# A change to a kernel

A Trainium2 kernel in Tile. Each change is traced through the code before it is run; then its result is given, and at the end why.

## The inputs

From the reference program:

~~~python
D_MODEL = 1024
BATCH = 1
SEQ = 512
DEPTH = 1
HEAD_DIM = 64
D_PLE = 256
A_WIDTH = D_MODEL // 2
A_HEADS = A_WIDTH // HEAD_DIM
MOBA_BLOCK = 256
MOBA_TOPK = 3
Q_BLOCK = 128
REL_BUCKETS = 32
REL_MAX_DIST = 128
B_WIDTH = D_MODEL // 4
POOL_WINDOWS = (2, 4, 8, 16)
B_GROUPS = len(POOL_WINDOWS)
B_GROUP = B_WIDTH // B_GROUPS
C_WIDTH = D_MODEL // 4
C_HEADS = C_WIDTH // HEAD_DIM
SGU_CHUNK = 128
D_MIX = A_WIDTH + B_WIDTH + C_WIDTH
IN_WIDTHS = (A_WIDTH,) * 4 + (B_WIDTH,) * 2 + (C_WIDTH,) * 3
D_IN = sum(IN_WIDTHS)
EPS = 1e-6
NEG = -1e30
kernel_name = "hybrid_moba_pool_sgu_trunk"
_drawn_inputs = setup_inputs
def setup_inputs(seed: int = 0) -> dict:
    key = jax.random.key(seed)
    ks = jax.random.split(key, 14)
    f32 = jnp.float32
    T = SGU_CHUNK
    return {
        'x': jax.random.normal(ks[0], (BATCH, SEQ, D_MODEL), f32),
        'p': jax.random.normal(ks[1], (DEPTH, BATCH, SEQ, D_PLE), f32),
        'norm_g': 1.0 + 0.1 * jax.random.normal(ks[2], (DEPTH, D_MODEL), f32),
        'w_in': jax.random.normal(ks[3], (DEPTH, D_MODEL, D_IN), f32) * D_MODEL ** -0.5,
        'w_out': jax.random.normal(ks[4], (DEPTH, D_MIX, D_MODEL), f32) * D_MIX ** -0.5,
        'rel_bias': 0.5 * jax.random.normal(ks[5], (REL_BUCKETS, A_HEADS), f32),
        'pool_w': jax.random.normal(ks[6], (DEPTH, B_GROUPS, B_GROUP, B_GROUP), f32) * B_GROUP ** -0.5,
        'pool_scale': 1.0 + 0.1 * jax.random.normal(ks[7], (DEPTH, B_WIDTH), f32),
        'sgu_w': jax.random.normal(ks[8], (DEPTH, C_HEADS, T, T), f32) * T ** -0.5,
        'sgu_b': 1.0 + 0.1 * jax.random.normal(ks[9], (DEPTH, C_HEADS, T), f32),
        'ple_w': jax.random.normal(ks[10], (DEPTH, D_PLE, D_MODEL), f32) * D_PLE ** -0.5,
        'ple_gate_w': jax.random.normal(ks[11], (DEPTH, D_MODEL, D_MODEL), f32) * D_MODEL ** -0.5,
        'final_g': 1.0 + 0.1 * jax.random.normal(ks[12], (D_MODEL,), f32),
    }
def setup_inputs(seed=0):
    import zlib
    import numpy as np
    out = dict(_drawn_inputs(seed))
    spreads = {}
    factors = {}
    for name, (base, spread) in spreads.items():
        noise = np.random.default_rng([zlib.crc32(name.encode()), seed]).standard_normal(out[name].shape)
        drawn = base * np.exp(spread * noise) if base else spread * noise
        out[name] = __import__('jax').numpy.asarray(drawn.astype(out[name].dtype))
    for name, factor in factors.items():
        out[name] = (out[name] * factor).astype(out[name].dtype)
    return out
~~~

## The kernel

This version passes the check below. Parts that the changes do not touch are left out, as marked.

~~~python
import math
from contextlib import ExitStack
import numpy as np
import concourse.bass as bass
import concourse.tile as tile
from concourse import mybir
from concourse.masks import make_identity
from concourse._compat import with_exitstack
F32 = mybir.dt.float32
F32R = mybir.dt.float32r
BF16 = mybir.dt.bfloat16
AF = mybir.ActivationFunctionType
ALU = mybir.AluOpType
P = 128
S = 512
D = 1024
NT = S // P
KD = D // P
HEADS = 8
HD = 64
DP = 256
EPS = 1e-6
BIG = 1e30
# ... lines 24 to 33 stand in the diff
    large = 16 + (np.log(nf / np.float32(16)) / np.float32(math.log(8.0)) * np.float32(16)).astype(np.int32)
    b = np.where(n < 16, n, np.minimum(large, 31))
    out = []
    for v in range(32):
        at = np.nonzero(b == v)[0]
        out.append((int(at[0]), int(at[-1])))
    return out
@with_exitstack
def trunk(ctx: ExitStack, tc: tile.TileContext, t: dict, out: bass.AP):
    nc = tc.nc
    pool = lambda name, **k: ctx.enter_context(tc.tile_pool(name=name, **k))
# ... lines 45 to 51 stand in the diff
    pa = pool("pa", bufs=5, space=bass.MemoryType.PSUM)
    ctx.enter_context(tc.manual_schedule())
    def f(ap):
        return ap.bitcast(F32)
    def bank(p, name):
        return p.tile([P, 512], F32, tag="mm" if p is pm else "at", name=name)
    def temp(name, dt=F32):
        return gen.tile([P, 512], dt, tag="t", name=name)
    def cut_into(hi, lo, raw):
        nc.scalar.activation(hi, raw, AF.Copy)
        nc.vector.tensor_tensor(lo, raw, f(hi), op=ALU.subtract)
    def three(ps, lh, ll, rh, rl, first, last):
        return [lambda: nc.tensor.matmul(ps, lh, rh, start=first, stop=False),
                lambda: nc.tensor.matmul(ps, lh, rl, start=False, stop=False),
                lambda: nc.tensor.matmul(ps, ll, rh, start=False, stop=last)]
    def go(mms, n=UNIT):
        for i, m in enumerate(mms):
            m()
            if i % n == n - 1:
                yield
    def run(mms):
        for m in mms:
            m()
    stream = ([t["wv"][c] for c in range(4)] + [t[n][m] for m in range(3) for n in ("wq", "wk")]
              + [t["wxb"][0], t["wq"][3], t["wk"][3], t["wxb"][1], t["wvc"][0], t["wvc"][1], t["wu"][0], t["wu"][1]]
              + [t["wg"][c] for c in GATES] + [t["wo"][m] for m in range(KD)] + [t["wpg"][e, c] for e in range(2) for c in range(4)])
    raws, parts, used = [], [], [0]
    def fetch(upto):
        while len(raws) < min(upto, len(stream)):
# ... lines 81 to 87 stand in the diff
            fetch(j + 1)
            if j >= len(stream) - 2:
                if not last_parts:
                    last_parts.extend(big.tile([P, 2, 1024], F32R, tag=n, name=f"last_{n}") for n in ("ph", "pl"))
# ... lines 92 to 104 stand in the diff
    pl_raw = [wp.tile([P, 1024], F32, tag="raw", name=f"raw_{n}") for n in ("pT", "plw0", "plw1")]
    for k in range(2):
        ks = slice(k * 512, (k + 1) * 512)
        nc.sync.dma_start(pl_raw[0][:, ks], t["pT"][:, ks])
        nc.sync.dma_start(pl_raw[1][:, ks], t["plw"][0][:, ks])
    nc.sync.dma_start(pl_raw[2], t["plw"][1])
    cols = const.tile([P, 10], F32, name="cols")
    nc.sync.dma_start(cols, t["cols"])
    relT = const.tile([HEADS, 32], F32, name="relT")
    nc.sync.dma_start(relT, t["relT"])
    xt = [big.tile([P, D], F32, tag="A", name=f"x_{j}", bufs=4) for j in range(4)]
    xk = [xt[k // 2][:, (k % 2) * 512:(k % 2 + 1) * 512] for k in range(KD)]
    for k in range(4):
        nc.sync.dma_start(xk[k], t["xT"][k])
    ident = const.tile([P, P], F32, name="ident")
    make_identity(nc, ident)
    flip = const.tile([P, P], F32, name="flip")
    nc.gpsimd.memset(flip, 0.0)
    nc.gpsimd.affine_select(flip, flip, pattern=[[1, P]], compare_op=ALU.not_equal, fill=1.0, base=-(P - 1), channel_multiplier=1)
    half = const.tile([P, 4], F32, name="half")
    nc.vector.memset(half, -0.5)
    ones = const.tile([P, 1], F32, name="ones")
    nc.vector.memset(ones, 1.0)
    warm = bank(pm, "ps_warm")
    zb = zero.bitcast(BF16)
    for _ in range(WARM):
        nc.tensor.matmul(warm, zb[:, :P], zb[:, :512], start=True, stop=True)
    tab = big.tile([HEADS, TW], F32, tag="ph", name="tab")
    nc.gpsimd.memset(tab, BIG)
    neg = const.tile([HEADS, 32], F32, name="neg")
    nc.gpsimd.tensor_scalar(neg, relT, -1.0, None, op0=ALU.mult)
    for b, (lo_d, hi_d) in enumerate(bucket_ranges()):
        n = hi_d - lo_d + 1
        a = 511 - hi_d
        nc.gpsimd.tensor_copy(tab[:, a:a + n], neg[:, b:b + 1].to_broadcast([HEADS, n]))
    tab_d = dram.tile([HEADS, TW], F32, name="tab_d")
    hth = big.tile([P, KD, S], F32R, tag="acth", name="hn_hi")
    htl = big.tile([P, KD, S], F32R, tag="actl", name="hn_lo")
    def gain(k):
        nc.scalar.activation(hth[:, k, :], xk[k], AF.Copy, scale=cols[:, k:k + 1])
        nc.vector.scalar_tensor_tensor(htl[:, k, :], xk[k], cols[:, k:k + 1], f(hth[:, k, :]), op0=ALU.mult, op1=ALU.subtract)
    pth, ptl = (wp.tile([P, 1024], F32R, tag=n, name=f"{n}_pT") for n in ("hi", "lo"))
    wh0, wl0 = (wp.tile([P, 1024], F32R, tag=n, name=f"{n}_plw0") for n in ("hi", "lo"))
    wh1, wl1 = (wp.tile([P, 1024], F32R, tag=n, name=f"{n}_plw1") for n in ("hi", "lo"))
    ple = [big.tile([P, D], F32, tag="ple", name=f"ple_{i}", bufs=4) for i in range(NT)]
    def ple_mm(ps, i, k, wh, wl):
        c = slice(k * 512 + i * P, k * 512 + (i + 1) * P)
        ks = slice(k * 512, (k + 1) * 512)
        run(three(ps, pth[:, c], ptl[:, c], wh[:, ks], wl[:, ks], k == 0, k == 1))
    ps0 = [bank(pa, f"ps_ple0{i}") for i in range(NT)]
    for k in range(2):
        ks = slice(k * 512, (k + 1) * 512)
        cut_into(pth[:, ks], ptl[:, ks], pl_raw[0][:, ks])
        cut_into(wh0[:, ks], wl0[:, ks], pl_raw[1][:, ks])
        for i in range(NT):
            ple_mm(ps0[i], i, k, wh0, wl0)
    fetch(1)
    for k in (4, 5):
        nc.sync.dma_start(xk[k], t["xT"][k])
    fetch(2)
    for k in (6, 7):
        nc.sync.dma_start(xk[k], t["xT"][k])
    cut_into(wh1, wl1, pl_raw[2])
    fetch(3)
    nc.sync.dma_start(tab_d, tab)
    gain(0)
    gain(1)
    for i in range(NT):
# ... lines 173 to 178 stand in the diff
    bias = []
    for h in range(HEADS):
        b_t = big.tile([P, 512], F32, tag="B", name=f"bias_{h}", bufs=8)
        nc.sync.dma_start(b_t, bass.AP(tensor=tab_d.tensor, offset=tab_d.offset + h * TW, ap=[[1, P], [1, 512]]))
        bias.append(b_t)
    for i in range(NT):
        ps = bank(pm, f"ps_ple1{i}")
        for k in range(2):
            ple_mm(ps, i, k, wh1, wl1)
        nc.scalar.activation(ple[i][:, 512:], ps, AF.Copy)
# ... lines 189 to 226 stand in the diff
        nc.scalar.activation(v4[:, :, 0::3, :], src, AF.Copy, scale=rstd[:, i:i + 1])
        for e in range(2):
# ... lines 229 to 234 stand in the diff
    for h in range(4):
        nc.sync.dma_start(sgb[(h % 2) * HD:(h % 2 + 1) * HD, h // 2, :],
                          bass.AP(tensor=t["sgb"].tensor, offset=t["sgb"].offset + h * P, ap=[[0, HD], [1, P]]))
    pw_raw = temp("pw_raw")[:, :256].rearrange("p (m q) -> p m q", m=2)
    nc.gpsimd.memset(pw_raw, 0.0)
    for g in range(4):
        r = slice((g % 2) * HD, (g % 2 + 1) * HD)
        nc.sync.dma_start(pw_raw[r, g // 2, r], t["pw"][g])
    inv = const.tile([P, 2], F32, name="inv")
    icnt = const.tile([P, 2, 16], F32, name="icnt")
    cnt = const.tile([P, 16], F32, name="cnt")
    nc.gpsimd.iota(cnt, pattern=[[1, 16]], base=1, channel_multiplier=0, allow_small_or_imprecise_dtypes=True)
    nc.gpsimd.affine_select(sg_raw.rearrange("p (h q) -> p h q", q=P), sg_raw.rearrange("p (h q) -> p h q", q=P),
                            pattern=[[0, 4], [1, P]], compare_op=ALU.is_ge, fill=0.0, base=0, channel_multiplier=-1)
    sgh = const.tile([P, 4 * P], F32R, name="sgh")
    sgl = const.tile([P, 4 * P], F32R, name="sgl")
    pwh = const.tile([P, 2, P], F32R, name="pwh")
    pwl = const.tile([P, 2, P], F32R, name="pwl")
    def prepare():
        cut_into(sgh, sgl, sg_raw)
        cut_into(pwh, pwl, pw_raw)
        for g, w in enumerate(WINDOWS):
            r = slice((g % 2) * HD, (g % 2 + 1) * HD)
# ... lines 258 to 264 stand in the diff
        mms = []
        for k in range(KD):
# ... lines 267 to 303 stand in the diff
        r = slice((h % 2) * HD, (h % 2 + 1) * HD)
        n = P * (i + 1)
        nn = max(n, 256)
        ps = bank(pa, f"ps_s{h}{i}")
        iq = slice(i * P, (i + 1) * P)
        nc.tensor.matmul(ps[:, :nn], qs[:, iq], kh[:, :nn], start=True, stop=False)
# ... lines 310 to 330 stand in the diff
        if i >= 2:
            nc.vector.tensor_tensor(st[:, 1:2], st[:, 1:2], st[:, 7:8], op=ALU.add)
        nc.vector.reciprocal(st[:, 2:3], st[:, 1:2])
        nc.vector.tensor_scalar(sc[:, :n], sc[:, :n], st[:, 2:3], None, op0=ALU.mult)
    def turn(h, i):
        if i == 0:
            heads[h] = [big.tile([P, NT, 512], F32R, tag=n, name=f"{n}_{h}") for n in ("ph", "pl")]
            for z in heads[h]:
                nc.gpsimd.memset(f(z[:, 3, 256:384]), 0.0)
        ph, pl = heads[h]
        n = i + 1
        ps = bank(pa, f"ps_t{h}{i}")
        for j in range(n):
# ... lines 344 to 350 stand in the diff
        if e == 0:
            yat[m] = temp(f"y_{m}")
        y = yat[m]
        ps = bank(pa, f"ps_o{h}")
        for j in range(NT):
            a = P * min(j, 2)
            lv = vst[j][:, h * P:(h + 1) * P]
            nc.tensor.matmul(ps[:, a:], lv, ph[:, j, a:], start=(j == 0), stop=False)
# ... lines 359 to 390 stand in the diff
            for k in range(KD):
                wh, wl = w[k // 4]
# ... lines 393 to 413 stand in the diff
            for a in range(2):
                vh, vl = vn[2 * half_ + a]
                c = slice(m * P, (m + 1) * P)
                w = slice(m * 256, (m + 1) * 256)
                run(three(ps[:, a * 256:(a + 1) * 256], vh[:, c], vl[:, c], sgh[:, w], sgl[:, w], True, True))
            p4 = ps.rearrange("p (a e q) -> p a e q", a=2, e=2)
            for e in range(2):
                r = slice(e * HD, (e + 1) * HD)
# ... lines 422 to 534 stand in the diff
        for z in range(2):
            nc.sync.dma_start(h_t[:, z * 512:(z + 1) * 512], t["xT"][2 * j + z])
            ht.append(h_t[:, z * 512:(z + 1) * 512])
    h2h = big.tile([P, KD, S], F32R, tag="acth", name="h_hi")
    h2l = big.tile([P, KD, S], F32R, tag="actl", name="h_lo")
    def part(m, ps, w, span):
        for c in span:
            cs = slice(c * P, (c + 1) * P)
            run(three(ps, w[0][:, cs], w[1][:, cs], yh[c], yl[c], c == GATES[0], c == GATES[-1]))
    def residual(m, ps):
        nc.vector.tensor_tensor(ht[m], ps, ht[m], op=ALU.add)
        cut_into(h2h[:, m, :], h2l[:, m, :], ht[m])
    w = take(2)
# ... lines 548 to 553 stand in the diff
    for m in range(2, KD):
# ... lines 555 to 560 stand in the diff
    def rows(i, e):
        tp = bank(pm, f"ps_hr{i}{e}")
        for k in range(4):
            nc.tensor.transpose(tp[:, k * P:(k + 1) * P], ht[4 * e + k][:, i * P:(i + 1) * P], ident)
        nc.scalar.activation(h2[i, e], tp, AF.Copy)
# ... lines 566 to 575 stand in the diff
        for k in (2 * c, 2 * c + 1):
# ... lines 577 to 582 stand in the diff
    nc.sync.dma_start(fg, bass.AP(tensor=t["fg"].tensor, offset=t["fg"].offset, ap=[[0, P], [1, D]]))
# ... lines 584 to 620 stand in the diff
        k = w.shape[0] // P
        v = w[:, c0:c1].reshape(k // kk, kk, P, c1 - c0)
        return v.transpose(0, 2, 1, 3).reshape(k // kk, P, kk * (c1 - c0))
    w = a["w_in"][0]
    col = lambda c: rows(w, c, c + P, KD)[0]
    o = {
        "xT": a["x"][0].T.reshape(KD, P, S),
        "pT": a["p"][0, 0].T.reshape(2, P, S).transpose(1, 0, 2).reshape(P, 2 * S),
        "plw": np.stack([rows(a["ple_w"][0], e * 512, (e + 1) * 512, 2)[0] for e in range(2)]),
        "wq": np.stack([col(m * P) for m in range(4)]),
        "wk": np.stack([col(512 + m * P) for m in range(4)]),
        "wv": rows(w, 1024, 1536, 2),
        "wg": np.stack([col(c) for c in (1536, 1664, 1792, 1920, 2304, 2432, 3072, 3200)]),
        "wxb": np.stack([col(2048 + m * P) for m in range(2)]),
        "wu": np.stack([col(2560 + m * P) for m in range(2)]),
        "wvc": rows(w, 2816, 3072, 4),
        "wo": np.stack([rows(a["w_out"][0], m * P, (m + 1) * P, KD)[0] for m in range(KD)]),
        "wpg": np.stack([rows(a["ple_gate_w"][0], e * 512, (e + 1) * 512, 2) for e in range(2)]),
        "relT": a["rel_bias"].T,
        "cols": np.concatenate([a["norm_g"][0].reshape(KD, P).T, a["pool_scale"][0].reshape(2, P).T], axis=1),
# ... lines 641 to 643 left out
        "fg": a["final_g"],
    }
    return {k: np.ascontiguousarray(v) for k, v in o.items()}
def kernel(**inputs):
    import concourse.bacc as _bacc
    from concourse.bass_utils import run_bass_kernel_spmd as _run
# ... lines 650 to 654 left out
    out = nc.dram_tensor("out_h", (S, D), F32, kind="ExternalOutput").ap()
# ... lines 656 to 658 left out
    return np.asarray(r.results[0]["out_h"]).reshape(1, S, D)
~~~

## The check

Each version is built for the chip and then run in the instruction-level simulator with its race detector on. The run must end, and the outputs must be finite and agree with the reference within bounds. A version can fail by a data race, a semaphore race, a deadlock, NaN or inf, wrong values, a read of memory that it has not written, or a refusal by the build. The simulator fills memory that was never written with NaN and refuses most reads of bytes that still belong to an earlier tile. Tile gives a tile its slot at its first write; tiles of one tag take their slots in the order in which the code first writes them, while other ready work may be reordered; a deadlock over slots is found when the kernel is built.

## Change 1, to the kernel above

~~~diff
--- before.py
+++ after.py
@@ -24,10 +24,12 @@
 WINDOWS = (2, 4, 8, 16)
 TW = 640
 GATES = (4, 5, 6, 7, 0, 1, 2, 3)
-UNIT = 8
-LAG = 3
+UNIT = 4
 WARM = 9
-POOL_WAIT = (2, 6)
+HELD = 6
+RATE = 1.12
+SS_AT = 2
+POOL_WAIT = (4, 12)
 def bucket_ranges():
     n = np.arange(0, S)
     nf = np.maximum(n, 1).astype(np.float32)
@@ -45,7 +47,7 @@
     const = pool("const", bufs=1)
     wp = pool("wp", bufs=3)
     big = pool("big", bufs=1)
-    gen = pool("gen", bufs=13)
+    gen = pool("gen", bufs=15)
     small = pool("small", bufs=4)
     dram = pool("dram", bufs=1, space=bass.MemoryType.DRAM)
     pm = pool("pm", bufs=3, space=bass.MemoryType.PSUM)
@@ -81,7 +83,13 @@
             raw = wp.tile([P, 1024], F32, tag="raw", name=f"raw_{len(raws)}")
             nc.sync.dma_start(raw, stream[len(raws)])
             raws.append(raw)
-    last_parts = []
+    last_parts, lows = [], []
+    def flush():
+        for z in lows:
+            z()
+        lows.clear()
+    def low(hi, lo, raw):
+        return lambda: nc.vector.tensor_tensor(lo, raw, f(hi), op=ALU.subtract)
     def cut(upto):
         while len(parts) < min(upto, len(stream)):
             j = len(parts)
@@ -92,13 +100,17 @@
                 hi, lo = (z[:, j - len(stream) + 2, :] for z in last_parts)
             else:
                 hi, lo = (wp.tile([P, 1024], F32R, tag=n, name=f"{n}_{j}") for n in ("hi", "lo"))
-            cut_into(hi, lo, raws[j])
+            nc.scalar.activation(hi, raws[j], AF.Copy)
+            lows.append(low(hi, lo, raws[j]))
             parts.append((hi, lo))
     def take(n=1):
         j = used[0]
         used[0] += n
+        flush()
         cut(max(j + n, j + 3))
-        fetch(len(parts) + 3)
+        if j == 0 or n > 1:
+            flush()
+        fetch(len(parts) + 3 - len(lows))
         return parts[j] if n == 1 else parts[j:j + n]
     zero = temp("zero")
     nc.vector.memset(zero, 0.0)
@@ -173,6 +185,7 @@
         nc.scalar.activation(ple[i][:, :512], ps0[i], AF.Copy)
         if i == 1:
             cut(1)
+            flush()
     gain(2)
     gain(3)
     fetch(4)
@@ -189,38 +202,32 @@
     for k in range(4, KD):
         gain(k)
     rstd = const.tile([P, NT], F32, name="rstd")
-    rstd2 = const.tile([P, NT], F32, name="rstd2")
-    rbc = const.tile([P, S], F32, name="rbc")
+    rbc = temp("rbc")
     sqs = temp("sqs")
-    vst = []
-    vps = [bank(pa, f"ps_v{i}") for i in range(NT)]
-    for c in range(4):
-        wh, wl = take()
-        for k in (2 * c, 2 * c + 1):
-            kk = k % 2
-            for i in range(NT):
-                run(three(vps[i], hth[:, k, i * P:(i + 1) * P], htl[:, k, i * P:(i + 1) * P],
-                          wh[:, kk * 512:(kk + 1) * 512], wl[:, kk * 512:(kk + 1) * 512], k == 0, k == KD - 1))
-        for k in range(4 * c, min(4 * c + 4, KD)):
-            if k == 0:
-                nc.scalar.activation(sqs, xk[k], AF.Square)
-            else:
-                sq_t = temp(f"sq_{k}")
-                nc.scalar.activation(sq_t, xk[k], AF.Square)
-                nc.gpsimd.tensor_tensor(sqs, sqs, sq_t, op=ALU.add)
-        if c == 2:
-            ps = bank(pm, "ps_ss")
-            for i in range(NT):
-                nc.tensor.matmul(ps[:, i:i + 1], sqs[:, i * P:(i + 1) * P], ones, start=True, stop=True)
-            ms = const.tile([P, NT], F32, name="ms")
-            nc.vector.tensor_scalar(ms, ps[:, :NT], 1.0 / D, EPS, op0=ALU.mult, op1=ALU.add)
-            nc.gpsimd.tensor_tensor(rstd, ms, half, op=ALU.pow)
-            nc.gpsimd.tensor_tensor(rstd2, rstd, rstd, op=ALU.mult)
-    ps = bank(pm, "ps_rbc")
-    for i in range(NT):
-        nc.tensor.matmul(ps[:, i * P:(i + 1) * P], rstd[:, i:i + 1].to_broadcast([P, P]), ident, start=True, stop=True)
-    nc.scalar.activation(rbc, ps, AF.Copy)
-    for i in range(NT):
+    sq_t = []
+    def square(k):
+        sq_t.append(temp(f"sq_{k}") if k else sqs)
+        nc.scalar.activation(sq_t[k], xk[k], AF.Square)
+        if k:
+            nc.vector.tensor_tensor(sqs, sqs, sq_t[k], op=ALU.add)
+    def row_scale():
+        ps = bank(pm, "ps_ss")
+        for i in range(NT):
+            nc.tensor.matmul(ps[:, i:i + 1], sqs[:, i * P:(i + 1) * P], ones, start=True, stop=True)
+        ms = const.tile([P, NT], F32, name="ms")
+        nc.vector.tensor_scalar(ms, ps[:, :NT], 1.0 / D, EPS, op0=ALU.mult, op1=ALU.add)
+        nc.gpsimd.tensor_tensor(rstd, ms, half, op=ALU.pow)
+    def row_scale_wide():
+        ps = bank(pm, "ps_rbc")
+        for i in range(NT):
+            nc.tensor.matmul(ps[:, i * P:(i + 1) * P], rstd[:, i:i + 1].to_broadcast([P, P]), ident, start=True, stop=True)
+        nc.scalar.activation(rbc, ps, AF.Copy)
+    def rescale(k):
+        hn = temp(f"hn_{k}")
+        nc.vector.scalar_tensor_tensor(hn, xk[k], cols[:, k:k + 1], rbc, op0=ALU.mult, op1=ALU.mult)
+        nc.scalar.activation(hth[:, k, :], hn, AF.Copy)
+        return low(hth[:, k, :], htl[:, k, :], hn)
+    def value(i):
         v_t = big.tile([P, D], F32R, tag="A", name=f"v_{i}", bufs=4)
         v4 = v_t.rearrange("p (m b c) -> p m b c", b=4, c=HD)
         src = vps[i].rearrange("p (m e c) -> p m e c", e=2, c=HD)
@@ -229,6 +236,28 @@
             nc.vector.scalar_tensor_tensor(v4[:, :, 1 + e, :], src[:, :, e, :], rstd[:, i:i + 1], f(v4[:, :, 3 * e, :]),
                                            op0=ALU.mult, op1=ALU.subtract)
         vst.append(v_t)
+    vst = []
+    vps = [bank(pa, f"ps_v{i}") for i in range(NT)]
+    for k in range(KD):
+        if k % 2 == 0:
+            wh, wl = take()
+        if k < 2:
+            for z in range(4 * k, 4 * k + 4):
+                square(z)
+        kk = k % 2
+        for i in range(NT):
+            run(three(vps[i], hth[:, k, i * P:(i + 1) * P], htl[:, k, i * P:(i + 1) * P],
+                      wh[:, kk * 512:(kk + 1) * 512], wl[:, kk * 512:(kk + 1) * 512], k == 0, k == KD - 1))
+        if k == SS_AT:
+            row_scale()
+        if k == SS_AT + 1:
+            row_scale_wide()
+        flush()
+    for k in range(KD):
+        lows.append(rescale(k))
+        if k:
+            lows.pop(0)()
+    flush()
     sg_raw = temp("sg_raw")
     nc.sync.dma_start(sg_raw, t["sgT"])
     sgb = const.tile([P, 2, P], F32, name="sgb")
@@ -258,7 +287,7 @@
             nc.vector.memset(inv[r, g // 2:g // 2 + 1], 1.0 / w)
             nc.vector.tensor_scalar(icnt[r, g // 2, :], cnt[r], float(w), None, op0=ALU.min)
         nc.vector.reciprocal(icnt, icnt)
-    qk, probs, sums, heads, yat = {}, {}, {}, {}, {}
+    qk, probs, sums, score, heads, yat = {}, {}, {}, {}, {}, {}
     def project(name):
         wh, wl = take()
         ps = bank(pm, f"ps_{name}")
@@ -267,37 +296,39 @@
             w1, w2 = wh[:, k * P:(k + 1) * P], wl[:, k * P:(k + 1) * P]
             mms += three(ps, w1, w2, hth[:, k, :], htl[:, k, :], k == 0, k == KD - 1)
         return ps, mms
+    side = []
     def make_q(m):
         ps, mms = project(f"q{m}")
         yield from go(mms)
         st = [gen.tile([P, 512], F32R, tag="q", name=f"qs_{2 * m + e}", bufs=4) for e in range(2)]
         b3 = lambda ap: ap.rearrange("p (i q) -> p i q", q=P)
-        q = temp(f"q_{m}")
-        nc.vector.scalar_tensor_tensor(q, ps, -1.0 / math.sqrt(HD), rbc, op0=ALU.mult, op1=ALU.mult)
-        for e in range(2):
-            r = slice(e * HD, (e + 1) * HD)
-            nc.scalar.activation(b3(st[e][r]), b3(q[r])[:, :, ::-1], AF.Copy)
-        for e in range(2):
-            r = slice(e * HD, (e + 1) * HD)
-            o = slice((1 - e) * HD, (2 - e) * HD)
-            nc.vector.tensor_tensor(b3(st[e][o]), b3(q[r])[:, :, ::-1], f(b3(st[e][r])), op=ALU.subtract)
-        qk[m] = st
+        r = [slice(e * HD, (e + 1) * HD) for e in range(2)]
+        def chain():
+            sc = -1.0 / math.sqrt(HD)
+            for e in range(2):
+                nc.scalar.activation(b3(st[e][r[e]]), b3(ps[r[e]])[:, :, ::-1], AF.Copy, scale=sc)
+            yield
+            for e in range(2):
+                nc.vector.scalar_tensor_tensor(b3(st[e][r[1 - e]]), b3(ps[r[e]])[:, :, ::-1], sc, f(b3(st[e][r[e]])),
+                                               op0=ALU.mult, op1=ALU.subtract)
+            qk[m] = [[z] for z in st]
+        side.append(chain())
     def make_k(m):
         ps, mms = project(f"k{m}")
         yield from go(mms)
-        kf = temp(f"k_{m}")
-        nc.vector.tensor_tensor(kf, ps, rbc, op=ALU.mult)
-        kl = gen.tile([P, 512], F32R, tag="kl", name=f"kl_{m}", bufs=2)
-        kh = [gen.tile([P, 512], F32R, tag="kh", name=f"kh_{2 * m + e}", bufs=4) for e in range(2)]
-        for e in range(2):
-            r = slice(e * HD, (e + 1) * HD)
-            nc.scalar.activation(kh[e][r], kf[r], AF.Copy)
-        for e in range(2):
-            r = slice(e * HD, (e + 1) * HD)
-            o = slice((1 - e) * HD, (2 - e) * HD)
-            nc.vector.tensor_tensor(kl[r], kf[r], f(kh[e][r]), op=ALU.subtract)
-            nc.scalar.activation(kh[e][o], kf[r], AF.Copy)
-        qk[m] = [(qk[m][e], kh[e], kl) for e in range(2)]
+        r = [slice(e * HD, (e + 1) * HD) for e in range(2)]
+        def chain():
+            kl = gen.tile([P, 512], F32R, tag="kl", name=f"kl_{m}", bufs=2)
+            kh = [gen.tile([P, 512], F32R, tag="kh", name=f"kh_{2 * m + e}", bufs=4) for e in range(2)]
+            for e in range(2):
+                nc.scalar.activation(kh[e][r[e]], ps[r[e]], AF.Copy)
+            yield
+            for e in range(2):
+                nc.vector.tensor_tensor(kl[r[e]], ps[r[e]], f(kh[e][r[e]]), op=ALU.subtract)
+                nc.scalar.activation(kh[e][r[1 - e]], ps[r[e]], AF.Copy)
+            for e in range(2):
+                qk[m][e] += [kh[e], kl]
+        side.append(chain())
     lim = 0.5 * BIG * 256.0 / math.sqrt(HD)
     def scores(h, i):
         qs, kh, kl = qk[h // 2][h % 2]
@@ -310,21 +341,31 @@
         nc.tensor.matmul(ps[:, :nn], qs[r, iq], kl[r, :nn], start=False, stop=True)
         sc = gen.tile([P, 512], F32, tag="p", name=f"s_{h}{i}", bufs=6)
         st = small.tile([P, 8], F32, tag="st", name=f"st_{h}{i}", bufs=8)
+        probs[h, i], sums[h, i] = sc, st
+        score[h, i] = ps
+        if i >= 2:
+            gs = gen.tile([P, 256], BF16, tag="gs", name=f"gs_{h}{i}", bufs=2)
+            nc.scalar.activation(gs, ps[:, :256], AF.Copy, accum_out=st[:, 2:3])
+    def lowest(h, i):
+        n = P * (i + 1)
+        sc, st, ps = probs[h, i], sums[h, i], score[h, i]
         b = bias[h][:, 512 - n:]
         if i < 2:
             nc.vector.tensor_tensor_reduce(sc[:, :n], ps[:, :n], b, 1.0, 3e38, ALU.add, ALU.min, st[:, 0:1])
-            nc.scalar.activation(sc[:, :n], sc[:, :n], AF.Exp, bias=st[:, 0:1], scale=-1.0, accum_out=st[:, 1:2])
         else:
-            gs = gen.tile([P, 256], BF16, tag="gs", name=f"gs_{h}{i}", bufs=2)
-            nc.scalar.activation(gs, ps[:, :256], AF.Copy, accum_out=st[:, 2:3])
             nc.vector.tensor_tensor_reduce(sc[:, :256], ps[:, :256], b[:, :256], 1.0, 3e38, ALU.add, ALU.min, st[:, 3:4])
             nc.vector.tensor_tensor_reduce(sc[:, 256:n], ps[:, 256:n], b[:, 256:], 1.0, 3e38, ALU.add, ALU.min, st[:, 4:5])
             nc.vector.tensor_scalar(st[:, 5:6], st[:, 2:3], lim, 1e38, op0=ALU.is_ge, op1=ALU.mult)
             nc.vector.scalar_tensor_tensor(st[:, 0:1], st[:, 3:4], st[:, 5:6], st[:, 4:5], op0=ALU.add, op1=ALU.min)
             nc.vector.tensor_tensor(st[:, 6:7], st[:, 0:1], st[:, 5:6], op=ALU.subtract)
+    def powers(h, i):
+        n = P * (i + 1)
+        sc, st = probs[h, i], sums[h, i]
+        if i < 2:
+            nc.scalar.activation(sc[:, :n], sc[:, :n], AF.Exp, bias=st[:, 0:1], scale=-1.0, accum_out=st[:, 1:2])
+        else:
             nc.scalar.activation(sc[:, :256], sc[:, :256], AF.Exp, bias=st[:, 6:7], scale=-1.0, accum_out=st[:, 1:2])
             nc.scalar.activation(sc[:, 256:n], sc[:, 256:n], AF.Exp, bias=st[:, 0:1], scale=-1.0, accum_out=st[:, 7:8])
-        probs[h, i], sums[h, i] = sc, st
     def normalise(h, i):
         n = P * (i + 1)
         sc, st = probs[h, i], sums[h, i]
@@ -344,7 +385,8 @@
             nc.tensor.transpose(ps[:, j * P:(j + 1) * P], probs[h, i][:, j * P:(j + 1) * P], flip)
         src = ps[:, :n * P].rearrange("p (j q) -> p j q", q=P)
         iq = slice(i * P, (i + 1) * P)
-        return lambda: cut_into(ph[:, :n, iq], pl[:, :n, iq], src)
+        nc.scalar.activation(ph[:, :n, iq], src, AF.Copy)
+        return low(ph[:, :n, iq], pl[:, :n, iq], src)
     def weigh(h):
         ph, pl = heads[h]
         m, e = h // 2, h % 2
@@ -359,32 +401,35 @@
             nc.tensor.matmul(ps[:, a:], lv, pl[:, j, a:], start=False, stop=(j == NT - 1))
         r = slice(e * HD, (e + 1) * HD)
         o = slice((1 - e) * HD, (2 - e) * HD)
-        def evacuate():
-            nc.scalar.activation(y[r], ps[o], AF.Copy)
-            nc.vector.tensor_tensor(y[r], ps[r], y[r], op=ALU.add)
-        return evacuate
+        nc.scalar.activation(y[r], ps[o], AF.Copy)
+        return lambda: nc.vector.tensor_tensor(y[r], ps[r], y[r], op=ALU.add)
     def attention():
         tiles = [(h, i) for h in range(HEADS) for i in range(NT)]
-        late = []
-        for s in range(len(tiles) + LAG + 2):
-            if 1 <= s <= len(tiles):
-                normalise(*tiles[s - 1])
-            for z in late:
-                z()
-            late = []
-            d = s - LAG - 1
-            if d >= 0 and d < len(tiles) and d % NT == NT - 1:
-                late.append(weigh(d // NT))
-            d = s - LAG
-            todo = turn(*tiles[d]) if 0 <= d < len(tiles) else None
-            if s < len(tiles):
-                scores(*tiles[s])
-            if todo:
-                todo()
-            yield
+        at = lambda d: tiles[d] if 0 <= d < len(tiles) else None
+        add = None
+        for s in range(len(tiles) + 4):
+            part = turn(*at(s - 2)) if at(s - 2) else None
+            if add:
+                add()
+                add = None
+            yield
+            if at(s - 3) and s % NT == 2:
+                add = weigh(at(s - 3)[0])
+            if at(s):
+                scores(*at(s))
+            if part:
+                part()
+            if at(s):
+                lowest(*at(s))
+            if at(s - 1):
+                normalise(*at(s - 1))
+            yield
+            if at(s):
+                powers(*at(s))
+            yield
+    vn = {}
     def make_vn():
         w = take(2)
-        vn = []
         for i in range(NT):
             ps = bank(pm, f"ps_vc{i}")[:, :256]
             mms = []
@@ -393,21 +438,24 @@
                 c = slice((k % 4) * 256, (k % 4 + 1) * 256)
                 mms += three(ps, hth[:, k, i * P:(i + 1) * P], htl[:, k, i * P:(i + 1) * P], wh[:, c], wl[:, c], k == 0, k == KD - 1)
             yield from go(mms, 2 * UNIT)
-            bs = small.tile([P, 6], F32, tag="bs", name=f"bs_{i}")
-            mv = small.tile([P, 4], F32, tag="mv", name=f"mv_{i}")
-            nc.vector.bn_stats(bs, ps)
-            nc.vector.bn_aggr(mv[:, :2], bs)
-            nc.gpsimd.tensor_scalar(mv[:, 2:3], mv[:, 1:2], rstd2[:, i:i + 1], EPS, op0=ALU.mult, op1=ALU.add)
-            nc.gpsimd.tensor_tensor(mv[:, 3:4], mv[:, 2:3], half[:, :1], op=ALU.pow)
-            nc.gpsimd.tensor_tensor(mv[:, 3:4], mv[:, 3:4], rstd[:, i:i + 1], op=ALU.mult)
-            yield
-            v = temp(f"vn_{i}")[:, :256]
-            nc.vector.tensor_scalar(v, ps, mv[:, 0:1], mv[:, 3:4], op0=ALU.subtract, op1=ALU.mult)
-            vs = temp(f"vns_{i}", F32R)
-            cut_into(vs[:, :256], vs[:, 256:], v)
-            vn.append((vs[:, :256], vs[:, 256:]))
-        yield vn
-    def mix(vn, m):
+            def chain(i=i, ps=ps):
+                bs = small.tile([P, 6], F32, tag="bs", name=f"bs_{i}")
+                mv = small.tile([P, 4], F32, tag="mv", name=f"mv_{i}")
+                nc.vector.bn_stats(bs, ps)
+                nc.vector.bn_aggr(mv[:, :2], bs)
+                nc.gpsimd.tensor_scalar(mv[:, 2:3], mv[:, 1:2], EPS, None, op0=ALU.add)
+                nc.gpsimd.tensor_tensor(mv[:, 3:4], mv[:, 2:3], half[:, :1], op=ALU.pow)
+                yield
+                yield
+                v = temp(f"vn_{i}")[:, :256]
+                nc.vector.tensor_scalar(v, ps, mv[:, 0:1], mv[:, 3:4], op0=ALU.subtract, op1=ALU.mult)
+                vs = temp(f"vns_{i}", F32R)
+                nc.scalar.activation(vs[:, :256], v, AF.Copy)
+                yield
+                low(vs[:, :256], vs[:, 256:], v)()
+                vn[i] = (vs[:, :256], vs[:, 256:])
+            side.append(chain())
+    def mix(m):
         y = temp(f"y_{6 + m}")
         for half_ in range(2):
             ps = bank(pm, f"ps_sg{m}{half_}")
@@ -422,113 +470,115 @@
                 nc.vector.tensor_tensor(
                     y[r, half_ * 256:(half_ + 1) * 256].rearrange("p (a q) -> p a q", a=2), p4[r, :, e, :],
                     sgb[r, m:m + 1, :].to_broadcast([HD, 2, P]), op=ALU.add)
-        nc.gpsimd.tensor_tensor(y, y, rbc, op=ALU.mult)
         yat[6 + m] = y
     def make_u(m):
         ps, mms = project(f"u{m}")
         yield from go(mms)
+        mix(m)
         nc.vector.tensor_tensor(yat[6 + m], ps, yat[6 + m], op=ALU.mult)
-    pooled = {}
     def pooling(m):
         ps, mms = project(f"xb{m}")
         yield from go(mms)
-        a = temp(f"pool_x{m}")
-        nc.vector.tensor_tensor(a, ps, rbc, op=ALU.mult)
-        two = [temp(f"pool_s{m}{z}") for z in range(2)]
-        w_lo, w_hi = WINDOWS[2 * m], WINDOWS[2 * m + 1]
-        step, src, dst = 1, a, 0
-        while 2 * step <= w_hi:
-            r = slice(0, P) if 2 * step <= w_lo else slice(HD, P)
-            d = two[dst]
-            nc.gpsimd.tensor_tensor(d[r, step:], src[r, step:], src[r, :512 - step], op=ALU.add)
-            nc.gpsimd.tensor_copy(d[r, :step], src[r, :step])
-            if 2 * step > w_lo:
-                nc.gpsimd.tensor_copy(d[:HD], src[:HD])
-            src, dst, step = d, 1 - dst, 2 * step
-        for _ in range(POOL_WAIT[m]):
-            yield
-        pf = two[dst]
-        nc.vector.scalar_tensor_tensor(pf[:, 16:], src[:, 16:], inv[:, m:m + 1], a[:, 16:], op0=ALU.mult, op1=ALU.subtract)
-        nc.vector.tensor_tensor(pf[:, :16], src[:, :16], icnt[:, m, :], op=ALU.mult)
-        nc.vector.tensor_tensor(pf[:, :16], pf[:, :16], a[:, :16], op=ALU.subtract)
-        ph, pl = temp(f"pooled_h{m}", F32R), temp(f"pooled_l{m}", F32R)
-        cut_into(ph, pl, pf)
-        yield
-        ps = bank(pm, f"ps_pool{m}")
-        run(three(ps, pwh[:, m, :], pwl[:, m, :], ph, pl, True, True))
-        y = temp(f"y_{4 + m}")
-        nc.scalar.activation(y, ps, AF.Copy, scale=cols[:, 8 + m:9 + m])
-        yat[4 + m] = y
+        def chain():
+            a = temp(f"pool_x{m}")
+            nc.scalar.activation(a, ps, AF.Copy)
+            two = [temp(f"pool_s{m}{z}") for z in range(2)]
+            w_lo, w_hi = WINDOWS[2 * m], WINDOWS[2 * m + 1]
+            step, src, dst = 1, a, 0
+            while 2 * step <= w_hi:
+                r = slice(0, P) if 2 * step <= w_lo else slice(HD, P)
+                d = two[dst]
+                nc.gpsimd.tensor_tensor(d[r, step:], src[r, step:], src[r, :512 - step], op=ALU.add)
+                nc.gpsimd.tensor_copy(d[r, :step], src[r, :step])
+                if 2 * step > w_lo:
+                    nc.gpsimd.tensor_copy(d[:HD], src[:HD])
+                src, dst, step = d, 1 - dst, 2 * step
+            for _ in range(POOL_WAIT[m]):
+                yield
+            pf = two[dst]
+            nc.vector.scalar_tensor_tensor(pf[:, 16:], src[:, 16:], inv[:, m:m + 1], a[:, 16:], op0=ALU.mult, op1=ALU.subtract)
+            nc.vector.tensor_tensor(pf[:, :16], src[:, :16], icnt[:, m, :], op=ALU.mult)
+            nc.vector.tensor_tensor(pf[:, :16], pf[:, :16], a[:, :16], op=ALU.subtract)
+            yield
+            ph, pl = temp(f"pooled_h{m}", F32R), temp(f"pooled_l{m}", F32R)
+            nc.scalar.activation(ph, pf, AF.Copy)
+            yield
+            low(ph, pl, pf)()
+            yield
+            ps2 = bank(pm, f"ps_pool{m}")
+            run(three(ps2, pwh[:, m, :], pwl[:, m, :], ph, pl, True, True))
+            y = temp(f"y_{4 + m}")
+            nc.scalar.activation(y, ps2, AF.Copy, scale=cols[:, 8 + m:9 + m])
+            yat[4 + m] = y
+        side.append(chain())
     yh, yl = {}, {}
-    y4 = []
+    y4, held, busy, credit = [], [], [], [0]
     def gate(c):
         ps, mms = project(f"g{c}")
         yield from go(mms)
-        sg = temp(f"sg_{c}")
-        nc.vector.tensor_tensor(sg, ps, rbc, op=ALU.mult)
-        nc.scalar.activation(sg, sg, AF.Silu)
-        nc.vector.tensor_tensor(sg, sg, yat[c], op=ALU.mult)
-        if c >= 4:
-            yh[c], yl[c] = (big.tile([P, 512], F32R, tag="B", name=f"y{n}_{c}", bufs=8) for n in "hl")
-        else:
-            if not y4:
-                y4.extend(big.tile([P, NT, 512], F32R, tag=n, name=f"y4{n}") for n in ("ph", "pl"))
-            yh[c], yl[c] = y4[0][:, c, :], y4[1][:, c, :]
-        cut_into(yh[c], yl[c], sg)
-    def beside(*gens):
-        gens = list(gens)
-        while gens:
-            for g in list(gens):
-                try:
-                    next(g)
-                except StopIteration:
-                    gens.remove(g)
-                    continue
-                yield
-    def main():
-        yield from make_q(0)
-        prepare()
-        yield from make_k(0)
-        yield "attention"
-        for m in (1, 2):
-            yield from make_q(m)
-            yield from make_k(m)
-        late = pooling(0)
-        for _ in range(3):
-            yield next(late)
-        side = [late]
-        def on(g):
-            for z in g:
-                for p in list(side):
-                    try:
-                        next(p)
-                    except StopIteration:
-                        side.remove(p)
-                yield z
-        yield from on(make_q(3))
-        yield from on(make_k(3))
-        late = pooling(1)
-        for _ in range(3):
-            yield next(late)
-        side.append(late)
-        vn = None
-        for z in on(make_vn()):
-            if z is None:
-                yield
+        def chain():
+            sg = temp(f"sg_{c}")
+            if len(yh) + len(held) < HELD:
+                held.append(c)
+                nc.scalar.activation(sg, ps, AF.Copy)
+                while busy:
+                    yield
+                for _ in range(GATES.index(c)):
+                    yield
+                nc.scalar.activation(sg, sg, AF.Silu)
             else:
-                vn = z
-        mix(vn, 0)
-        yield from on(make_u(0))
-        mix(vn, 1)
-        yield from on(make_u(1))
-        for c in GATES:
-            yield from on(gate(c))
-    att = None
-    for z in main():
-        if z == "attention":
-            att = attention()
-        if att is not None:
-            next(att, None)
+                nc.scalar.activation(sg, ps, AF.Silu)
+            yield
+            nc.vector.tensor_tensor(sg, sg, yat[c], op=ALU.mult)
+            if c >= 4:
+                hi, lo = (big.tile([P, 512], F32R, tag="B", name=f"y{n}_{c}", bufs=8) for n in "hl")
+            else:
+                if not y4:
+                    y4.extend(big.tile([P, NT, 512], F32R, tag=n, name=f"y4{n}") for n in ("ph", "pl"))
+                hi, lo = y4[0][:, c, :], y4[1][:, c, :]
+            nc.scalar.activation(hi, sg, AF.Copy)
+            yield
+            low(hi, lo, sg)()
+            yh[c], yl[c] = hi, lo
+        side.append(chain())
+    def tick():
+        flush()
+        for g in list(side):
+            try:
+                next(g)
+            except StopIteration:
+                side.remove(g)
+        credit[0] += RATE
+        while busy and credit[0] >= 1:
+            credit[0] -= 1
+            try:
+                next(busy[0])
+            except StopIteration:
+                busy.clear()
+    def through(g):
+        for _ in g:
+            tick()
+    through(make_q(0))
+    prepare()
+    for i in range(NT):
+        value(i)
+    through(make_k(0))
+    while side:
+        tick()
+    credit[0] = 0
+    busy.append(attention())
+    for m in (1, 2):
+        through(make_q(m))
+        through(make_k(m))
+    through(pooling(0))
+    through(make_q(3))
+    through(make_k(3))
+    through(pooling(1))
+    through(make_vn())
+    through(make_u(0))
+    through(make_u(1))
+    for c in GATES:
+        through(gate(c))
     ht = []
     for j in range(4):
         h_t = big.tile([P, D], F32, tag="A", name=f"h_{j}", bufs=4)
@@ -548,6 +598,8 @@
     ps = [bank(pm, f"ps_h{m}") for m in range(2)]
     for m in range(2):
         part(m, ps[m], w[m], GATES[:-1])
+        while side:
+            tick()
     for m in range(2):
         part(m, ps[m], w[m], GATES[-1:])
         residual(m, ps[m])
@@ -555,6 +607,7 @@
         w = take()
         ps = bank(pm, f"ps_h{m}")
         part(m, ps, w, GATES)
+        flush()
         residual(m, ps)
     h2 = {(i, e): big.tile([P, 512], F32, tag="B", name=f"h2_{i}{e}", bufs=8) for e in range(2) for i in range(NT)}
     sq = const.tile([P, 4 * NT], F32, name="sq")
@@ -566,10 +619,17 @@
     def gated(i, c0, n, ps, dst, acc):
         g = temp(f"gate_{i}{c0}")[:, :n]
         nc.scalar.activation(g, ps, AF.Sigmoid)
+        yield
         nc.vector.tensor_tensor(g, g, ple[i][:, c0:c0 + n], op=ALU.mult)
         nc.vector.tensor_tensor(dst, g, dst, op=ALU.add)
+        yield
         junk = gen.tile([P, 512], BF16, tag="junk", name=f"fsq_{i}{c0}", bufs=2)
         nc.scalar.activation(junk[:, :n], dst, AF.Square, accum_out=acc)
+    def norm(i, n):
+        v1 = small.tile([P, 2], F32, tag="fv", name=f"fv_{i}")
+        nc.vector.scalar_tensor_tensor(v1[:, 0:1], sq[:, 4 * i:4 * i + 1], D * EPS, sq[:, 4 * i + n:4 * i + n + 1], op0=ALU.add, op1=ALU.add)
+        nc.gpsimd.tensor_tensor(v1[:, 1:2], v1[:, 0:1], half[:, :1], op=ALU.pow)
+        return v1[:, 1:2]
     ps = [bank(pa, f"ps_g0{i}") for i in range(NT)]
     for c in range(4):
         wh, wl = take()
@@ -577,6 +637,7 @@
             z = slice((k % 2) * 512, (k % 2 + 1) * 512)
             for i in range(NT):
                 run(three(ps[i], h2h[:, k, i * P:(i + 1) * P], h2l[:, k, i * P:(i + 1) * P], wh[:, z], wl[:, z], k == 0, k == KD - 1))
+        flush()
         for n in (2 * c, 2 * c + 1):
             rows(n % NT, n // NT)
     fg = wp.tile([P, D], F32, tag="raw", name="fg")
@@ -584,37 +645,44 @@
     nc.gpsimd.tensor_scalar(fg, fg, math.sqrt(D), None, op0=ALU.mult)
     w = take(4)
     for i in range(NT):
-        gated(i, 0, 512, ps[i], h2[i, 0], sq[:, 4 * i:4 * i + 1])
-    for i in range(NT):
-        cuts = ((0, 512),) if i < NT - 1 else ((0, 256), (256, 512))
-        if i == NT - 1:
-            nc.vector.tensor_tensor(h2[i, 0], h2[i, 0], fg[:, :512], op=ALU.mult)
-        for n, (a, b) in enumerate(cuts):
-            ps = bank(pa, f"ps_g1{i}{n}")[:, :b - a]
-            for k in range(KD):
-                wh, wl = w[k // 2]
-                z = slice((k % 2) * 512 + a, (k % 2) * 512 + b)
-                run(three(ps, h2h[:, k, i * P:(i + 1) * P], h2l[:, k, i * P:(i + 1) * P], wh[:, z], wl[:, z], k == 0, k == KD - 1))
-            gated(i, 512 + a, b - a, ps, h2[i, 1][:, a:b], sq[:, 4 * i + 1 + n:4 * i + 2 + n])
-            if len(cuts) == 2 and n == 0:
-                nc.vector.tensor_tensor(h2[i, 1][:, :256], h2[i, 1][:, :256], fg[:, 512:768], op=ALU.mult)
-                nc.vector.tensor_tensor(sq[:, 4 * i:4 * i + 1], sq[:, 4 * i:4 * i + 1], sq[:, 4 * i + 1:4 * i + 2], op=ALU.add)
-        v1 = small.tile([P, 2], F32, tag="fv", name=f"fv_{i}")
-        n = len(cuts)
-        nc.vector.scalar_tensor_tensor(v1[:, 0:1], sq[:, 4 * i:4 * i + 1], D * EPS, sq[:, 4 * i + n:4 * i + n + 1], op0=ALU.add, op1=ALU.add)
-        nc.gpsimd.tensor_tensor(v1[:, 1:2], v1[:, 0:1], half[:, :1], op=ALU.pow)
-        rs = slice(i * P, (i + 1) * P)
-        if i < NT - 1:
+        side.append(gated(i, 0, 512, ps[i], h2[i, 0], sq[:, 4 * i:4 * i + 1]))
+    def second(i, a, b, n):
+        ps = bank(pa, f"ps_g1{i}{n}")[:, :b - a]
+        mms = []
+        for k in range(KD):
+            wh, wl = w[k // 2]
+            z = slice((k % 2) * 512 + a, (k % 2) * 512 + b)
+            mms += three(ps, h2h[:, k, i * P:(i + 1) * P], h2l[:, k, i * P:(i + 1) * P], wh[:, z], wl[:, z], k == 0, k == KD - 1)
+        yield from go(mms)
+        def chain():
+            yield from gated(i, 512 + a, b - a, ps, h2[i, 1][:, a:b], sq[:, 4 * i + 1 + n:4 * i + 2 + n])
+            if i == NT - 1:
+                if n == 0:
+                    nc.vector.tensor_tensor(h2[i, 1][:, a:b], h2[i, 1][:, a:b], fg[:, 512 + a:512 + b], op=ALU.mult)
+                    nc.vector.tensor_tensor(sq[:, 4 * i:4 * i + 1], sq[:, 4 * i:4 * i + 1], sq[:, 4 * i + 1:4 * i + 2], op=ALU.add)
+                return
+            r = norm(i, 1)
+            yield
             for e in range(2):
                 es = slice(e * 512, (e + 1) * 512)
-                nc.vector.scalar_tensor_tensor(h2[i, e], h2[i, e], v1[:, 1:2], fg[:, es], op0=ALU.mult, op1=ALU.mult)
-                nc.sync.dma_start(out[rs, es], h2[i, e])
-        else:
-            nc.vector.scalar_tensor_tensor(h2[i, 1][:, 256:], h2[i, 1][:, 256:], v1[:, 1:2], fg[:, 768:], op0=ALU.mult, op1=ALU.mult)
-            nc.scalar.activation(h2[i, 0], h2[i, 0], AF.Copy, scale=v1[:, 1:2])
-            nc.vector.tensor_scalar(h2[i, 1][:, :256], h2[i, 1][:, :256], v1[:, 1:2], None, op0=ALU.mult)
-            nc.sync.dma_start(out[rs, 512:], h2[i, 1])
-            nc.scalar.dma_start(out[rs, :512], h2[i, 0])
+                nc.vector.scalar_tensor_tensor(h2[i, e], h2[i, e], r, fg[:, es], op0=ALU.mult, op1=ALU.mult)
+                nc.sync.dma_start(out[i * P:(i + 1) * P, es], h2[i, e])
+        side.append(chain())
+    for i in range(NT - 1):
+        through(second(i, 0, 512, 0))
+    i = NT - 1
+    nc.gpsimd.tensor_tensor(h2[i, 0], h2[i, 0], fg[:, :512], op=ALU.mult)
+    through(second(i, 0, 256, 0))
+    through(second(i, 256, 512, 1))
+    while side:
+        tick()
+    r = norm(i, 2)
+    rs = slice(i * P, (i + 1) * P)
+    nc.scalar.activation(h2[i, 0], h2[i, 0], AF.Copy, scale=r)
+    nc.vector.scalar_tensor_tensor(h2[i, 1][:, 256:], h2[i, 1][:, 256:], r, fg[:, 768:], op0=ALU.mult, op1=ALU.mult)
+    nc.vector.tensor_scalar(h2[i, 1][:, :256], h2[i, 1][:, :256], r, None, op0=ALU.mult)
+    nc.sync.dma_start(out[rs, 512:], h2[i, 1])
+    nc.scalar.dma_start(out[rs, :512], h2[i, 0])
 def _layout(i):
     a = {k: np.asarray(v) for k, v in i.items()}
     def rows(w, c0, c1, kk):
~~~

### Trace

1. Hunks in order.
- Constants: `UNIT` becomes 4, `LAG` goes, and `HELD`, `RATE`, `SS_AT` and a new `POOL_WAIT` arrive.
- `gen`: 15 slots of tag `t`.
- `cut`/`take`: low halves are deferred into `lows`, and the prefetch is shortened by their number.
- Norm: `rbc` becomes a temp, `rstd2` goes, and `rescale` rewrites `hth`/`htl`. `value(i)` is a function.
- `make_q`, `make_k`, `make_vn`, `pooling`, `gate`: evacuations become chains in `side`.
- Attention: three yields per tile, in the parts `lowest`, `powers` and `normalise`. `weigh` moves after `turn`.
- `tick`/`through` replace `main`. The tail uses `gated`, `second` and `norm`.

2. Space, in bytes per partition.
- `gen`: t 30720, q 8192, kl 4096, kh 8192, p 12288, gs 1024, junk 2048; total 66560.
- `wp`: 9 × 4096 = 36864.
- `big`: A 16384, ph 8192, pl 8192, acth 16384, actl 16384, ple 16384, B 16384; total 98304.
- `small`: about 640. `const`: about 8928 with 32-byte padding.
- The sum is 211296 against about 212,800 (about 208 KiB usable in the Trainium skill's SBUF page). It fits by about 1,500.

3. Are low halves written before their matmuls? `take` flushes first, then cuts up to `j + 3`, so part j was cut two takes earlier. `if j == 0 or n > 1: flush()` covers the first take and the multiple ones. Raw slots on a single take: part j+2 pending, j+3 and j+4 fetched, three in all. After `take(2)`, the next take has two pending and fetches one. `fg` takes the raw slot that the flush inside the c loop frees. Stream order wq0, wk0, wq1, wk1, wq2, wk2, wxb0, wq3, wk3, wxb1, wvc, wu, wg matches the calls.

4. Does the rescale break values? `vps` is accumulated from unnormalised `hth`, and `value` applies `rstd`. `rescale` follows all of those matmuls and is the last reader of `xk`, so `v_i` may take the tag A slots afterwards. Later projections read normalised `hth`, so removing `rbc` from q, k, gates and pooling is consistent. `EPS` is now added straight to a true variance, which is right.

5. PSUM. `pm` has 3 banks. A `vc` bank is read last on the third tick of the next tile, so two are live, and `ps_pool` opens and closes within one step as a third. `mix` runs beside one `ps_u`. In `pa`, four `vps` are released before attention starts. Both fit.

6. Tag `t`: around tick 63 there are four `vns`, one `vn`, `pf`, `ph`, `pl` and four y tiles, 12 of 15. In the gates there are eight y and at most five sg. It fits.

7. Chain readiness. `mix(0)` needs `vn[3]`: its chain needs four ticks and `make_u(0)` gives six. Attention has 36 × 3 = 108 calls and ends at tick 98. The held gates wait on `busy`, and the B tag is first rewritten after that. This closes.

8. Tag `ph`, `bufs=1`. `turn(1, 0)` runs at s = 6, segment A (call 19), and its `nc.gpsimd.memset(f(z[:, 3, 256:384]), 0.0)` is the first write of `ph_1`. `weigh(0)`, which reads `ph_0`, is written at call 20. The memset therefore stands before the last readers of the tile whose only slot it needs. Is that a cycle? The weigh matmuls need nothing from the Pool work behind the memset, and the transposes of `turn(1, 0)` write only PSUM. With engine queues running independently it resolves; with a strict overall order it does not.

9. Tag `q`, `bufs=4`, filled by m = 0 and m = 1. A projection is 24 matmuls, `UNIT = 4`, so 6 ticks. Calls of attention after tick T number floor(1.12 T), and `scores` of tile s stands at call 3s + 2. The chain of q2 starts at tick 19 (q1 1-6, k1 7-12, q2 13-18), when 20 calls are done. `qs_5` needs the slot of `qs_1`, last read by `scores(1, 3)`, s = 7, call 23. The wait is forward again. The PE work ahead of it is `turn(1, 1)`, whose `normalise(1, 1)` stands at call 20, already written. No cycle between queues.

10. q3: k2 takes ticks 19-24, pooling(0) 25-30, q3 31-36, so its chain starts at tick 37, and `side` runs before `busy`. Calls done: floor(40.32) = 40. `nc.scalar.activation(b3(st[e][r[e]]), ...)` for e = 1 first writes `qs_7`. `qs_6` takes the slot of `qs_2`. The other slots hold `qs_3`, `qs_4` and `qs_5`, of which `qs_3` retires first, at `scores(3, 3)`, s = 15, call 47.
- What does the PE queue hold ahead of call 47? At call 46, `turn(3, 1)` transposes `probs[3, 1]`.
- That tile is finished by `normalise(3, 1)` at call 44, which reads the output of `powers(3, 1)`, the Exp at call 42.
- Call 42 is on ScalarE, behind the `qs_7` write of tick 37.
So the ScalarE write of `qs_7` waits for PE `scores(3, 3)`, PE waits at the transposes for VectorE's `normalise(3, 1)`, and that waits for an Exp queued behind the `qs_7` write. The Trainium skill's PSUM page calls ScalarE and VectorE strict FIFO, and its TensorE page says matmuls stay in program order. The circle is closed if the written order is kept.

11. Could the order be changed to escape? Ready work may be moved past a blocked first write: the Exp does not depend on `qs_7`, so a scheduler that lifts it removes this link of the circle. The kernel enters `tc.manual_schedule()`, which points to the written order being kept; the printed lines do not settle it.

12. k3: chain at tick 43, calls done floor(47.04) = 47, so `kh_6`, `kh_7` and `kl_3` find `scores(3, 3)` written. k2 at tick 25 has 26 calls against 23 needed. Both close.

13. Tail: `second` makes 24 matmuls and its chain drains by `while side: tick()` before `norm(i, 2)`. `fg` is scaled on Pool in SBUF, which is legal. `last_parts` take `ph`/`pl` after the parts that read `y4`. Nothing open.

14. Weighing: values, space, PSUM and initialisation hold. The open places are slots asked for before the last reader is written: `ph_1` before `weigh(0)`, and `qs_7`, where the in-order queues form a real circle. The forecast is a deadlock over slots, found at the build, with a pass left if ready work may overtake the blocked write.

Verdict before the run: it deadlocks (chance of passing: 41 in 100).

### Result

The version deadlocked.

~~~text
DeadlockException: Deadlock detected!
Tile qs_7_1120 (needed by I-1134, InstActivation from kernel.py::309) is waiting for a slot of tag 'q' of pool 'gen' (bufs=4); all of that tag's slots are held by qs_3_673, qs_4_860, qs_5_861, qs_6_1119.
Tile raw_18_1306 (needed by I-1307, InstDMACopy from kernel.py::84) is waiting for a slot of tag 'raw' of pool 'wp' (bufs=3); all of that tag's slots are held by raw_15_1031, raw_16_1124, raw_17_1232.
If the tiles on a line above must be live at the same time, raise bufs= for their tag or give some of them another tag.
  line 724, in kernel: with tile.TileContext(nc) as tc:
~~~

## Trying a fix

Step 10 found this: `qs_7` on tag `q` finds `qs_3` to `qs_6` holding its four slots, with `scores(3, 3)` not yet written. `raw_18` follows, waiting on casts behind it. A fifth slot is needed; about 1,500 spare bytes require one of `t`'s fifteen.

~~~diff
--- before.py
+++ after.py
@@ -48,5 +48,5 @@
     wp = pool("wp", bufs=3)
     big = pool("big", bufs=1)
-    gen = pool("gen", bufs=15)
+    gen = pool("gen", bufs=14)
     small = pool("small", bufs=4)
     dram = pool("dram", bufs=1, space=bass.MemoryType.DRAM)
@@ -301,5 +301,5 @@
         ps, mms = project(f"q{m}")
         yield from go(mms)
-        st = [gen.tile([P, 512], F32R, tag="q", name=f"qs_{2 * m + e}", bufs=4) for e in range(2)]
+        st = [gen.tile([P, 512], F32R, tag="q", name=f"qs_{2 * m + e}", bufs=5) for e in range(2)]
         b3 = lambda ap: ap.rearrange("p (i q) -> p i q", q=P)
         r = [slice(e * HD, (e + 1) * HD) for e in range(2)]
~~~

With five slots, `qs_6` follows `qs_1`, read last at call 23, and `qs_7` follows `qs_2`, read last at call 35; 40 calls precede both. No query tile then waits for a later reader. Space stays 211296 bytes. Tag `t` keeps 14 slots against a recounted peak of 12. The main risk is a hidden second fault: `kh_6` clears call 47 with no call to spare, and the tail has not been scheduled yet. Chance of passing: 82 in 100.

The patched version passed the check.

The pass confirms that a fifth `q` slot ends the wait; the patched version was not run on a chip. The patch cures the fault and gives up one `t` slot. "A fifth slot is needed" and "require" are false: more attention calls before tick 37 would also do, and another tag could give up the bytes. "`kh_6` clears call 47" is false: it follows `kh_2`, done at call 35; `kh_7` and `kl_3` need call 47.

## Why change 1 failed

The rule comes from the code and the result: under `tc.manual_schedule()` the written order of an engine is kept, so a slot's last reader must not depend on work written, on the same engine, behind the write that claims the slot.

Before the change, `UNIT = 8` gave 3 yields per projection, and each yield carried one attention call that wrote a whole tile's scores. q3 was written after 19 such calls, and `scores(3, 3)` was the 16th, so four slots were enough.

On a chip. The build stops while the instructions are being ordered, so no program exists and nothing reaches a chip.

The trace in hindsight. Step 10 decided it, and its numbers recount. The result settles step 11's doubt: the Exp was not lifted over the blocked write.

Step 8's doubt about `ph_1` is not named by the message. The patched version keeps the same order there (call 19 before call 20) and passes, so it is no deadlock in that version.

Step 3 is false in a detail: "the next take has two pending and fetches one". After `take(2)` at j, `fetch(len(parts) + 3)` has already reached j + 6 tiles. The next take asks for j + 5 + 3 − 2 = j + 6, so it fetches none. The slots still suffice.

To carry over. When a change re-interleaves hand-ordered streams under `tc.manual_schedule()`, count for each first write of a reused slot how far the other stream has got. Then check whether the slot's last reader depends on work written behind that write on the same engine.
